# Dependency declarations of the weight-slab loads into the retired hb buffer for the last FFN down-projection

A Trainium2 kernel in raw Bass for eight cores, reviewed for correctness before it was run.

## The reference

~~~python
import math
import jax, jax.numpy as jnp
from jax import lax
import numpy as np
D_MODEL = 1024
BATCH = 8
SEQ = 2048
DEPTH = 2
N_META = 16
D_A = D_MODEL // 2
D_B = D_MODEL // 2
CONV_A_WIDTH = 31
POOL_WINDOWS = (2, 4, 8, 16)
N_POOL = len(POOL_WINDOWS)
POOL_C = D_B // N_POOL
D_IN_AB = 2 * D_A + D_B
D_C = D_MODEL
CONV_C_WIDTH = 3
D_IN_C = 3 * D_C
D_FF = 2816
CONV_F_WIDTH = 3
DEEPNORM_ALPHA = (2.0 * DEPTH) ** 0.25
DEEPNORM_BETA = (8.0 * DEPTH) ** -0.25
LN_EPS = 1e-5
N_EVEN = (DEPTH + 1) // 2
N_ODD = DEPTH // 2
kernel_name = "hybrid_conformer_pool_shortconv_encoder"
def layer_norm(x, g, b):
    x32 = x.astype(jnp.float32)
    mu = jnp.mean(x32, axis=-1, keepdims=True)
    var = jnp.mean(jnp.square(x32 - mu), axis=-1, keepdims=True)
    y = (x32 - mu) * lax.rsqrt(var + LN_EPS) * g.astype(jnp.float32) + b.astype(jnp.float32)
    return y.astype(x.dtype)
def dwconv(x, w, b):
    k = w.shape[0]
    pad = k // 2
    y = lax.conv_general_dilated(
        x, w[:, None, :].astype(x.dtype), window_strides=(1,), padding=[(pad, pad)],
        dimension_numbers=("NWC", "WIO", "NWC"), feature_group_count=x.shape[-1])
    return y + b
def multiscale_pool(u):
    bsz, length = u.shape[0], u.shape[1]
    u32 = u.astype(jnp.float32)
    csum = jnp.concatenate(
        [jnp.zeros((bsz, 1) + u.shape[2:], jnp.float32), jnp.cumsum(u32, axis=1)], axis=1)
    t = jnp.arange(length)
    outs = []
    for g, w in enumerate(POOL_WINDOWS):
        lo = jnp.clip(t - w // 2, 0, length)
        hi = jnp.clip(t + (w - w // 2), 0, length)
        s = jnp.take(csum[:, :, g], hi, axis=1) - jnp.take(csum[:, :, g], lo, axis=1)
        cnt = (hi - lo).astype(jnp.float32)
        outs.append(s / cnt[None, :, None] - u32[:, :, g])
    return jnp.stack(outs, axis=2).astype(u.dtype)
def mixer_ab(x, w_in, b_in, conv_w, conv_b, n_g, n_b, pool_w, pool_scale, w_out, b_out):
    bsz, length, _ = x.shape
    h = x @ w_in + b_in
    a_val, a_gate, u_b = jnp.split(h, [D_A, 2 * D_A], axis=-1)
    a = a_val * jax.nn.sigmoid(a_gate)
    a = dwconv(a, conv_w, conv_b)
    a = jax.nn.silu(layer_norm(a, n_g, n_b))
    p = multiscale_pool(u_b.reshape(bsz, length, N_POOL, POOL_C))
    p = jnp.einsum("blgc,gcd->blgd", p, pool_w).reshape(bsz, length, D_B) * pool_scale
    return jnp.concatenate([a, p], axis=-1) @ w_out + b_out
def mixer_c(x, w_in, b_in, conv_w, conv_b, w_out, b_out):
    h = x @ w_in + b_in
    bg, cg, v = jnp.split(h, 3, axis=-1)
    y = bg * dwconv(cg * v, conv_w, conv_b)
    return y @ w_out + b_out
def conv_glu(x, w_up, b_up, conv_w, conv_b, w_down, b_down):
    h = x @ w_up + b_up
    g, v = jnp.split(h, 2, axis=-1)
    g = dwconv(g, conv_w, conv_b)
    return (jax.nn.silu(g) * v) @ w_down + b_down
def setup_inputs(seed: int = 0) -> dict:
    key = jax.random.key(seed)
    ks = iter(jax.random.split(key, 40))
    nrm = lambda shape, s: jax.random.normal(next(ks), shape, jnp.float32) * s
    d = D_MODEL
    return {
        "x": nrm((BATCH, SEQ, d), 1.0),
        "meta_tokens": nrm((N_META, d), 1.0),
        "w_in_ab": nrm((N_EVEN, d, D_IN_AB), d ** -0.5),
        "b_in_ab": nrm((N_EVEN, D_IN_AB), 0.02),
        "conv_a_w": nrm((N_EVEN, CONV_A_WIDTH, D_A), CONV_A_WIDTH ** -0.5),
        "conv_a_b": nrm((N_EVEN, D_A), 0.02),
        "norm_a_g": 1.0 + nrm((N_EVEN, D_A), 0.05),
        "norm_a_b": nrm((N_EVEN, D_A), 0.02),
        "pool_w": nrm((N_EVEN, N_POOL, POOL_C, POOL_C), POOL_C ** -0.5),
        "pool_scale": 1.0 + nrm((N_EVEN, D_B), 0.1),
        "w_out_ab": nrm((N_EVEN, D_A + D_B, d), (D_A + D_B) ** -0.5 * DEEPNORM_BETA),
        "b_out_ab": nrm((N_EVEN, d), 0.02),
        "w_in_c": nrm((N_ODD, d, D_IN_C), d ** -0.5),
        "b_in_c": nrm((N_ODD, D_IN_C), 0.02),
        "conv_c_w": nrm((N_ODD, CONV_C_WIDTH, D_C), CONV_C_WIDTH ** -0.5),
        "conv_c_b": nrm((N_ODD, D_C), 0.02),
        "w_out_c": nrm((N_ODD, D_C, d), D_C ** -0.5 * DEEPNORM_BETA),
        "b_out_c": nrm((N_ODD, d), 0.02),
        "mix_ln_g": 1.0 + nrm((DEPTH, d), 0.05),
        "mix_ln_b": nrm((DEPTH, d), 0.02),
        "ffn_w_up": nrm((DEPTH, d, 2 * D_FF), d ** -0.5),
        "ffn_b_up": nrm((DEPTH, 2 * D_FF), 0.02),
        "ffn_conv_w": nrm((DEPTH, CONV_F_WIDTH, D_FF), CONV_F_WIDTH ** -0.5),
        "ffn_conv_b": nrm((DEPTH, D_FF), 0.02),
        "ffn_w_down": nrm((DEPTH, D_FF, d), D_FF ** -0.5 * DEEPNORM_BETA),
        "ffn_b_down": nrm((DEPTH, d), 0.02),
        "ffn_ln_g": 1.0 + nrm((DEPTH, d), 0.05),
        "ffn_ln_b": nrm((DEPTH, d), 0.02),
    }
def reference(x, meta_tokens, w_in_ab, b_in_ab, conv_a_w, conv_a_b, norm_a_g, norm_a_b,
              pool_w, pool_scale, w_out_ab, b_out_ab, w_in_c, b_in_c, conv_c_w, conv_c_b,
              w_out_c, b_out_c, mix_ln_g, mix_ln_b, ffn_w_up, ffn_b_up, ffn_conv_w,
              ffn_conv_b, ffn_w_down, ffn_b_down, ffn_ln_g, ffn_ln_b):
    bsz = x.shape[0]
    meta = jnp.broadcast_to(meta_tokens[None].astype(x.dtype), (bsz, N_META, x.shape[-1]))
    h = jnp.concatenate([meta, x], axis=1)
    for i in range(DEPTH):
        if i % 2 == 0:
            j = i // 2
            m = mixer_ab(h, w_in_ab[j], b_in_ab[j], conv_a_w[j], conv_a_b[j], norm_a_g[j],
                         norm_a_b[j], pool_w[j], pool_scale[j], w_out_ab[j], b_out_ab[j])
        else:
            j = i // 2
            m = mixer_c(h, w_in_c[j], b_in_c[j], conv_c_w[j], conv_c_b[j], w_out_c[j], b_out_c[j])
        h = layer_norm(DEEPNORM_ALPHA * h + m, mix_ln_g[i], mix_ln_b[i])
        f = conv_glu(h, ffn_w_up[i], ffn_b_up[i], ffn_conv_w[i], ffn_conv_b[i],
                     ffn_w_down[i], ffn_b_down[i])
        h = layer_norm(DEEPNORM_ALPHA * h + f, ffn_ln_g[i], ffn_ln_b[i])
    return h[:, N_META:]
~~~

## The kernel before

This version passed the check below.

Parts that the change does not touch are left out, as marked.

~~~python
import sys
import numpy as np
from contextlib import ExitStack
import concourse.bass as bass
import concourse.mybir as mybir
from concourse.bass_utils import run_bass_kernel_spmd
F32 = mybir.dt.float32
BF16 = mybir.dt.bfloat16
AF = mybir.ActivationFunctionType
ALU = mybir.AluOpType
D = 1024
NCH = 8
SEQ = 2048
NMETA = 16
T = SEQ + NMETA
TT = 344
NT = 6
HT = 3 * TT
TW = 348
CUT = {"m0": 1032, "f0": 1031, "m1": 1030, "f1": 1029}
ENDS = {"f0": 1032, "m1": 1031, "f1": 1030}
LAST = 1917
POINTS = sorted({0, TT, 2 * TT, HT + TT, HT + 2 * TT, LAST, T} | set(CUT.values()))
NSEG = len(POINTS) - 1
def out_tiles(stage):
    B = CUT[stage]
    return [(0, TT), (TT, 2 * TT), (2 * TT, B), (B, HT + TT), (HT + TT, HT + 2 * TT), (HT + 2 * TT, T)]
def in_tiles(stage):
    B = ENDS[stage]
# ... lines 30 to 33 left out
DFF = 2816
NFC = 22
ALPHA = 4.0 ** 0.25
EPS = 1e-5
HALO = 15
PVECS = [
# ... lines 40 to 44 left out
PCOL = {}
# ... lines 46 to 49 left out
NPCOL = _c
DCOL = {"hbg": 0, "hbv": 4, "ag": 8, "cc": 8 + 32, "eps": 8 + 64, "w1b": 8 + 65}
NDCOL = 8 + 65 + 44
GA_M0IN, GA_M0OUT, GA_F0UP, GA_M1IN, GA_M1OUT, GA_F1UP = 0, 6, 10, 32, 44, 48
NGA = 70
# ... lines 55 to 129 left out
class Op:
    __slots__ = ("eng", "fn", "reads", "writes", "dma", "deps", "signal", "sigval", "waits", "tag", "pos")
    def __init__(self, eng, fn, reads, writes, dma):
        self.eng, self.fn, self.reads, self.writes, self.dma = eng, fn, tuple(reads), tuple(writes), dma
        self.deps = []
        self.signal = False
        self.sigval = 0
        self.waits = []
class Sched:
    ENGS = ("pe", "act", "dve", "pool", "sp")
    def __init__(self):
        self.ops = []
        self.pending = []
        self.in_deferred = False
    def op(self, eng, fn, reads=(), writes=(), dma=None):
        touched = set(reads) | set(writes)
        if self.pending and not self.in_deferred:
# ... lines 147 to 150 left out
            if last >= 0:
                items = self.pending[:last + 1]
                del self.pending[:last + 1]
                self._run(items)
        o = Op(eng, fn, reads, writes, dma)
        o.tag = sys._getframe(1).f_lineno
        self.ops.append(o)
# ... lines 158 to 185 left out
    def analyze(self):
# ... lines 187 to 190 left out
        for o in self.ops:
# ... lines 192 to 204 left out
            for d in deps:
                if d is o or id(d) in seen:
                    continue
                seen.add(id(d))
                if d.dma is None and d.eng == "pe" and o.eng == "pe":
                    continue
                if d.dma is not None:
                    o.deps.append(d)
                else:
# ... lines 214 to 226 left out
        for o in self.ops:
            if o.dma is not None:
                cnt[o.dma] = cnt.get(o.dma, 0) + 16
                o.sigval = cnt[o.dma]
            elif o.signal:
                cnt[o.eng] = cnt.get(o.eng, 0) + 1
                o.sigval = cnt[o.eng]
        waited = {e: {} for e in self.ENGS}
        for o in self.ops:
            need = {}
            for d in o.deps:
                key = d.dma if d.dma is not None else d.eng
                if d.sigval > need.get(key, 0):
                    need[key] = d.sigval
# ... lines 241 to 246 left out
    def sem_keys(self):
        keys = []
        for o in self.ops:
            k = o.dma if o.dma is not None else (o.eng if o.signal else None)
            if k is not None and k not in keys:
                keys.append(k)
        return keys
    def emit(self, eng, handle, sems):
        for o in self.ops:
# ... lines 256 to 261 left out
            for key, v in held:
                inst.wait_op(sems[key], v, "sem-ge")
            if o.dma is not None:
                inst.then_inc(sems[o.dma], 16)
            elif o.signal:
                inst.then_inc(sems[eng], 1)
# ... lines 268 to 276 left out
def build(n_stages=4, max_ops=None):
    nc = bass.Bass("TRN2", target_bir_lowering=False, dynamic_dma_scratch_size=8192)
    S = Sched()
    es = ExitStack()
    def dram(name, shape, kind):
        return nc.dram_tensor(name, shape, F32, kind=kind).ap()
# ... lines 283 to 289 left out
    def sb(name, shape, dt):
        return es.enter_context(nc.sbuf_tensor(name, shape, dt))
    hb = sb("hb", [128, NCH, T], BF16)
    hr = sb("hr", [128, NCH, T], F32)
    HW = T - min(CUT.values())
    ARENA_E = NFC * HW
    arena = sb("arena", [128, ARENA_E], BF16)
    ringA = sb("ringA", [128, 4, 8, 256], BF16)
    RB_SLOTS = 3
    ringB = sb("ringB", [128, RB_SLOTS, NFC, 128], BF16)
    PT = sb("PT", [128, NPCOL], F32)
    DT = sb("DT", [128, NDCOL], F32)
    CT = sb("CT", [128, 128], F32)
# ... lines 303 to 310 left out
    ZZ_KEYS = [("zb", c) for c in range(NCH)] + [("zsq", c) for c in range(NCH)]
    st = sb("st", [128, 1, 2, TW], F32)
    NTF = 4
    tf = sb("tf", [128, NTF, 352], F32)
    GW = HW + 3
# ... lines 316 to 320 left out
    ps = [es.enter_context(nc.psum_tensor(f"ps{i}", [128, 512], F32)) for i in range(8)]
    def aview(off, c, w):
        return arena[:, off:off + c * w].rearrange("p (c w) -> p c w", c=c)
    AW = HT + 2 * HALO
# ... lines 325 to 330 left out
    CVW = HW + 3
# ... lines 332 to 338 left out
    RB_KEYS = [("rB", s) for s in range(RB_SLOTS)]
# ... lines 340 to 349 left out
    NGBANK = 6
# ... lines 351 to 383 left out
    def a_prefetch(upto):
        while ring["a_next"] <= min(upto, len(a_order) - 1):
# ... lines 386 to 388 left out
            S.op("pool", lambda e, s=s, g=g: e.dma_start(out=ringA[:, s], in_=wA[g], max_dma_last_dim=4096),
                 writes=[("rA", s)], dma=("dA", s))
            ring["a_next"] += 1
    def a_group(expect, ahead=3):
# ... lines 393 to 398 left out
    def b_prefetch(upto):
        while ring["b_next"] <= min(upto, len(b_order) - 1):
# ... lines 401 to 403 left out
            S.op("pool", lambda e, s=s, g=g: e.dma_start(out=ringB[:, s], in_=wB[g], max_dma_last_dim=4096),
                 writes=[("rB", s)], dma=("dB", s))
            ring["b_next"] += 1
    def b_slab(expect):
# ... lines 408 to 613 left out
    STAGES = ("m0", "f0", "m1", "f1")
    def main_ln_item(ln_idx, t, final, span=None):
# ... lines 616 to 642 left out
        def store(c0=0, c1=NCH):
            o0 = max(a, NMETA)
            S.op("sp", lambda e: e.dma_start(out=outT[:, c0:c1, o0 - NMETA:b - NMETA], in_=hr[:, c0:c1, o0:b]),
                 reads=[k for ks in keys[c0:c1] for k in ks], dma="osem")
        return dict(src=src, keys=keys, nch=NCH, n=b - a, ones=ones8, epi=epi, outs=[("hb", i) for i in segs(a, b)],
                    after=(store if final and (span is None or span[1] != T) else None))
# ... lines 649 to 678 left out
    def stage_m0(h, ph):
# ... lines 680 to 768 left out
            if True:
                if True:
                    wd = 2 ** (g + 1)
                    bA, kA = bank()
                    def taps(pe, bA=bA, g=g, wd=wd, a=a):
                        inst = None
                        ks = list(range(-(wd // 2), wd // 2))
                        for i, k in enumerate(ks):
                            c0 = col(a) + k
                            lhs = negI[:, g, :] if k == 0 else ident[:, :]
                            inst = pe.matmul(bA[:, 0:TT], lhs, ubuf[:, g, c0:c0 + TT], start=(i == 0), stop=(i == len(ks) - 1))
                        return inst
                    S.op("pe", taps, reads=["ident", "negI"] + ukeys(g), writes=[kA])
                    pb, kp = pbslot()
                    S.op("act", lambda e, bA=bA, pb=pb, wd=wd: e.activation(out=pb[:, 0:TT], in_=bA[:, 0:TT], func=AF.Identity,
                                                                           bias=0.0, scale=1.0 / wd),
                         reads=[kA], writes=[kp])
                    for edge in (0, 1):
                        if (edge == 0 and a != 0) or (edge == 1 and b != T):
                            continue
                        cb_ = g * 32 + 16 * edge
                        e0 = 0 if edge == 0 else TT - 8
                        ei = state["et"]
                        state["et"] = 1 - ei
                        et = etmp[:, ei, :]
                        ke = ("et", ei)
                        S.op("dve", lambda e, bA=bA, e0=e0, cb_=cb_, et=et: e.tensor_tensor(
                            out=et, in0=bA[:, e0:e0 + 8], in1=CT[:, cb_:cb_ + 8], op=ALU.mult),
                            reads=[kA, "CT"], writes=[ke])
                        S.op("dve", lambda e, pb=pb, e0=e0, cb_=cb_, g=g, a=a: e.tensor_tensor(
                            out=pb[:, e0:e0 + 8], in0=ubuf[:, g, col(a) + e0:col(a) + e0 + 8], in1=CT[:, cb_ + 8:cb_ + 16], op=ALU.mult),
                            reads=["CT"] + ukeys(g), writes=[kp])
                        S.op("dve", lambda e, pb=pb, e0=e0, et=et: e.tensor_tensor(
                            out=pb[:, e0:e0 + 8], in0=pb[:, e0:e0 + 8], in1=et, op=ALU.add),
                            reads=[kp, ke], writes=[kp])
                    def part2(pb=pb, kp=kp, g=g, a=a, t=t):
                        bP, kP = bank()
                        S.op("pe", lambda pe: pe.matmul(bP[:, 0:TT], poolw[:, g, :], pb[:, 0:TT], start=True, stop=True),
                             reads=[kp, "poolw"], writes=[kP])
                        S.op("act", lambda e: e.activation(out=cat[:, 4 + g, a - lo:a - lo + TT], in_=bP[:, 0:TT],
                                                             func=AF.Identity, bias=0.0, scale=pcol("pool_scale", g)),
                             reads=[kP, "PT"], writes=[("msrc", 4 + g, t), ("catmem2",)])
                    S.pe_unit()
                    return part2
        def p_lna():
            items = []
            for (a, b, t) in otiles:
                src = lambda c, a=a: ac32[:, c, a - lo:a - lo + TT]
                keys = [[("ac32", c, t)] for c in range(4)]
                def epi(c, a=a, t=t, src=src, keys=keys):
                    S.op("act", lambda e: e.activation(out=cat[:, c, a - lo:a - lo + TT], in_=src(c), func=AF.Silu,
                                                         bias=pcol("norm_a_b", c), scale=pcol("norm_a_g", c)),
                         reads=keys[c] + ["PT"] + RB_KEYS, writes=[("msrc", c, t), ("catmem",)])
                lna = dict(src=src, keys=keys, nch=4, n=TT, ones=ones4, epi=epi, outs=[("msrc", c, t) for c in range(4)],
                           xr=RB_KEYS)
                items.append(lna)
            if h == 0:
                ln_chain(items, base=1, per=7, split0=False)
            else:
                A, B, C = items
                B["alt"] = True
                C["alt"] = 3
                ln_triple(A, B, C)
        def p_out():
            scale_hr(100)
            out_proj(h, cat, GA_M0OUT, 0, final=(n_stages == 1), stride=(1 if h == 0 else 4))
        for p in ph:
            {"in": p_in, "conv": p_conv, "lna": p_lna, "out": p_out}[p]()
    def taps(buf, cb, n, w0, w2, kbuf, kcb):
        S.op("dve", lambda e: e.scalar_tensor_tensor(out=cb[:, 0:n], in0=buf[:, 0:n], scalar=w0, in1=cb[:, 0:n],
                                                     op0=ALU.mult, op1=ALU.add),
             reads=kbuf + kcb + ["PT"], writes=kcb)
        S.op("dve", lambda e: e.scalar_tensor_tensor(out=cb[:, 0:n], in0=buf[:, 2:n + 2], scalar=w2, in1=cb[:, 0:n],
                                                     op0=ALU.mult, op1=ALU.add),
             reads=kbuf + kcb + ["PT"], writes=kcb)
    def stage_ffn(l, h):
        stage = STAGES[2 * l + 1]
        otl = out_tiles(stage)[3 * h:3 * h + 3]
        itl = in_tiles(stage)[3 * h:3 * h + 3]
        lo, hi = otl[0][0], otl[2][1]
        nh = hi - lo
        tiles = [h * 3 + i for i in range(3)]
        ga0 = GA_F0UP if l == 0 else GA_F1UP
        cw = lambda k, j: pcol("ffn_conv_w", (l * 3 + k) * 22 + j)
        if l == 0 and h == 0:
            b_prefetch(RB_SLOTS - 1)
        for x in range(2):
            pad = 0 if h == 0 else nh + 1
            S.op("pool", lambda e, x=x, pad=pad: e.memset(gb2[:, x, pad:pad + 1], 0.0), writes=[("g2", x, y) for y in range(5)])
        cbs = [(cb2[:, 0, :], [("cb", 0)]), (cb2[:, 1, :], [("cb", 1)]),
               (tf.rearrange("p s w -> p (s w)"), [("tf", i) for i in range(NTF)])]
        def g_part(j, wslot, wk):
            x = j % 2
            gb = gb2[:, x, :]
            cb, kcb = cbs[j % 3]
            if h == 1:
                S.op("pool", lambda e: e.tensor_copy(out=gb[:, 0:1], in_=gsave[:, j:j + 1]),
                     reads=[("gsave", j)], writes=[("g2", x, 3)])
            for i in range(3):
                (a, b), (oa, ob) = itl[i], otl[i]
                n, no = b - a, ob - oa
                S.op("pe", lambda pe, i=i, a=a, b=b: mm_hb(pe, ps[i], wslot, 0, a, b),
                     reads=[wk] + hb_keys(a, b), writes=[("ps", i)])
                S.op("act", lambda e, i=i, a=a, n=n: e.activation(
                    out=gb[:, a - lo + 1:a - lo + 1 + n], in_=ps[i][:, 0:n], func=AF.Identity,
                    bias=pcol("ffn_b_up", l * 44 + j), scale=1.0),
                    reads=[("ps", i), "PT"], writes=[("g2", x, i)])
                S.op("act", lambda e, i=i, oa=oa, no=no: e.activation(
                    out=cb[:, oa - lo:oa - lo + no], in_=ps[i][:, 0:no], func=AF.Identity,
                    bias=dcol("w1b", l * 22 + j), scale=cw(1, j)),
                    reads=[("ps", i), "PT", "DT"], writes=kcb)
                S.pe_unit()
            if j:
                silu(j - 1)
            taps(gb, cb, nh, cw(0, j), cw(2, j), [("g2", x, y) for y in range(5)], kcb)
            if h == 0:
                S.op("pool", lambda e: e.tensor_copy(out=gsave[:, j:j + 1], in_=gb[:, nh:nh + 1]),
                     reads=[("g2", x, 2)], writes=[("gsave", j)])
        def silu(j):
            cb, kcb = cbs[j % 3]
            S.op("act", lambda e: e.activation(out=cb[:, 0:nh], in_=cb[:, 0:nh], func=AF.Silu),
                 reads=kcb, writes=kcb)
        def v_part(j, wslot, wk):
            cb, kcb = cbs[j % 3]
            for i in range(3):
                a, b = otl[i]
                n = b - a
                S.op("pe", lambda pe, i=i, a=a, b=b: mm_hb(pe, ps[3 + i], wslot, 128, a, b),
                     reads=[wk] + hb_keys(a, b), writes=[("ps", 3 + i)])
                S.op("dve", lambda e, i=i, a=a, n=n: e.scalar_tensor_tensor(
                    out=hid[:, j, a - lo:a - lo + n], in0=ps[3 + i][:, 0:n],
                    scalar=pcol("ffn_b_up", l * 44 + 22 + j), in1=cb[:, a - lo:a - lo + n],
                    op0=ALU.add, op1=ALU.mult),
                    reads=[("ps", 3 + i), "PT"] + kcb, writes=[("hid", j, tiles[i])])
                S.pe_unit()
        final = (n_stages == 2 * l + 2)
        prev = None
        for j in range(NFC):
            cur = a_group(ga0 + j, ahead=2)
            g_part(j, *cur)
            if prev is not None:
                v_part(j - 1, *prev)
                a_prefetch(a_use["i"] + 2)
            prev = cur
            if final and h == 1 and j == 1:
                b_prefetch(b_use["i"] + RB_SLOTS - 1)
            if final and h == 1 and j in (6, 12, 20):
                slab_load(l, {6: 3, 12: 4, 20: 5}[j])
        silu(NFC - 1)
        v_part(NFC - 1, *prev)
        if final and h == 1:
            final_down(l, lo, tiles)
            return
        for oc in range(8):
            wslot, wk = b_slab(l * 8 + oc)
            for i, t in enumerate(tiles):
                a, b = otl[i]
                n = b - a
                bk, kb = bank()
                def down(pe, k0, k1, bk=bk, a=a, n=n, wslot=wslot):
                    inst = None
                    for kc in range(k0, k1):
                        inst = pe.matmul(bk[:, 0:n], wslot[:, kc, :], hid[:, kc, a - lo:a - lo + n],
                                         start=(kc == 0), stop=(kc == NFC - 1))
                    return inst
                cuts = [0, NFC - 1, NFC] if oc == 0 else [0, NFC]
                for k0, k1 in zip(cuts, cuts[1:]):
                    S.op("pe", lambda pe, k0=k0, k1=k1, down=down: down(pe, k0, k1),
                         reads=[wk] + [("hid", kc, t) for kc in range(k0, k1)], writes=[kb])
                S.op("dve", lambda e, bk=bk, oc=oc, a=a, b=b, n=n: e.tensor_tensor(out=hr[:, oc, a:b], in0=bk[:, 0:n],
                                                                                   in1=hr[:, oc, a:b], op=ALU.add),
                     reads=[kb] + hr_keys(oc, a, b), writes=hr_keys(oc, a, b))
                S.pe_unit()
        ln_chain([main_ln_item(2 * l + 1, t, final) for t in tiles], stride=(4 if h == 0 else 1))
    HB_LO, HB_HI = 0, CUT["f1"]
    def slab_pieces(oc):
        if oc < 6:
            blocks = [(HB_LO, q) for q in range((oc - 3) * 22, min(64, (oc - 2) * 22))]
        else:
            blocks = [(HB_HI, q) for q in range((oc - 6) * 22, (oc - 5) * 22)]
        return blocks
    def slab_tile(oc, kc):
        blocks = slab_pieces(oc)
        if kc >= len(blocks):
            return ringA[:, (len(a_order) - 4) % 4, 0, (kc - len(blocks)) * 128:(kc - len(blocks) + 1) * 128]
        off, q = blocks[kc]
        x = off + (q % 8) * 128
        return hb[:, q // 8, x:x + 128]
    def slab_load(l, oc):
        blocks = slab_pieces(oc)
        g = l * 8 + oc
        cut = CUT["f1"]
        region = [("hb", i) for i in (segs(0, cut) if oc < 6 else segs(cut, T))]
        k0 = 0
        while k0 < len(blocks):
            off, q = blocks[k0]
            n = min(8 - q % 8, len(blocks) - k0)
            x = off + (q % 8) * 128
            S.op("pool", lambda e, k0=k0, n=n, q=q, x=x: e.dma_start(
                out=hb[:, q // 8, x:x + n * 128].rearrange("p (k m) -> p k m", k=n), in_=wB[g, :, k0:k0 + n, :]),
                writes=[("fB", oc, k0)] + (region if k0 == 0 else []), reads=([] if k0 == 0 else region), dma=("dF", oc))
            k0 += n
        if k0 < NFC:
            s_ = (len(a_order) - 4) % 4
            S.op("pool", lambda e, k0=k0: e.dma_start(
                out=ringA[:, s_, 0, 0:(NFC - k0) * 128].rearrange("p (k m) -> p k m", k=NFC - k0), in_=wB[g, :, k0:NFC, :]),
                writes=[("fB", oc, k0), ("rA", s_)], dma=("dF", oc))
    def final_down(l, lo, tiles):
        for oc in (6, 7):
            slab_load(l, oc)
        st_t = out_tiles(STAGES[2 * l + 1])[3:6]
        spans = [st_t[0], st_t[1], (st_t[2][0], LAST), (LAST, T)]
        ring = [b_slab(l * 8 + oc) for oc in range(3)]
        S.flush()
        bg = []
        def step(n):
            for _ in range(min(n, len(bg))):
                bg.pop(0)()
        for (a, b) in spans:
            n = b - a
            it = main_ln_item(2 * l + 1, None, True, span=(a, b))
            pre = ln_prelude_ops(it)
            ht = [tiles[i] for i in range(3) if st_t[i][0] < b and a < st_t[i][1]]
            for oc in range(8):
                bk, kb = bank()
                if oc < 3:
                    wt, wk = (lambda kc, oc=oc: ring[oc][0][:, kc, :]), [ring[oc][1]]
                else:
                    wt, wk = (lambda kc, oc=oc: slab_tile(oc, kc)), \
                        [("fB", oc, k) for k in range(NFC)]
                def down(pe, bk=bk, a=a, n=n, wt=wt):
                    inst = None
                    for kc in range(NFC):
                        inst = pe.matmul(bk[:, 0:n], wt(kc), hid[:, kc, a - lo:a - lo + n],
                                         start=(kc == 0), stop=(kc == NFC - 1))
                    return inst
                S.op("pe", down, reads=wk + [("hid", kc, t) for kc in range(NFC) for t in ht], writes=[kb])
                step(2)
                S.op("dve", lambda e, bk=bk, oc=oc, a=a, b=b, n=n: e.tensor_tensor(
                    out=hr[:, oc, a:b], in0=bk[:, 0:n], in1=hr[:, oc, a:b], op=ALU.add),
                    reads=[kb] + hr_keys(oc, a, b), writes=hr_keys(oc, a, b))
                pre[oc]()
            step(100)
            p0, A, B, C = ln_pieces(it, split=True)
            bg.extend(p0.parts)
            for k in range(NCH + 2):
                def run(k=k, A=A, B=B, C=C):
                    if k < NCH:
                        A[k]()
                    if 0 <= k - 1 < NCH:
                        B[k - 1]()
                    if 0 <= k - 2 < NCH:
                        C[k - 2]()
                bg.append(run)
        step(100)
    def stage_m1(h):
        otl = out_tiles("m1")[3 * h:3 * h + 3]
        itl = in_tiles("m1")[3 * h:3 * h + 3]
        lo, hi = otl[0][0], otl[2][1]
        nh = hi - lo
        if h == 0:
            S.op("pool", lambda e: e.memset(cvb[:, :, 0:1], 0.0),
                 writes=[("cv", j, "pad") for j in range(8)] + [("hid", kc, t) for kc in range(NFC) for t in range(NT)])
        else:
            S.op("pool", lambda e: e.memset(cvb[:, :, nh + 1:nh + 2], 0.0), writes=[("cv", j, "pad") for j in range(8)])
            S.op("pool", lambda e: e.tensor_copy(out=cvb[:, :, 0:1], in_=gsave[:, 0:8].rearrange("p (c w) -> p c w", w=1)),
                 reads=[("gsave", j) for j in range(8)], writes=[("cv", j, "pad") for j in range(8)])
        tiles = [h * 3 + i for i in range(3)]
        def cv_unit(j, wslot, wk):
            for i in range(3):
                a, b = itl[i]
                n = b - a
                bc, kc_ = bank()
                bv, kv = bank()
                S.op("pe", lambda pe, bc=bc, a=a, b=b: mm_hb(pe, bc, wslot, 0, a, b), reads=[wk] + hb_keys(a, b), writes=[kc_])
                S.op("pe", lambda pe, bv=bv, a=a, b=b: mm_hb(pe, bv, wslot, 128, a, b), reads=[wk] + hb_keys(a, b), writes=[kv])
                vb, kvb = tfslot()
                def finish(bc=bc, kc_=kc_, bv=bv, kv=kv, vb=vb, kvb=kvb, n=n, i=i, a=a):
                    S.op("act", lambda e: e.activation(out=vb[:, 0:n], in_=bv[:, 0:n], func=AF.Identity,
                                                       bias=pcol("b_in_c", 16 + j), scale=1.0),
                         reads=[kv, "PT"], writes=[kvb])
                    S.op("dve", lambda e: e.scalar_tensor_tensor(
                        out=cvb[:, j, a - lo + 1:a - lo + 1 + n], in0=bc[:, 0:n], scalar=pcol("b_in_c", 8 + j), in1=vb[:, 0:n],
                        op0=ALU.add, op1=ALU.mult),
                        reads=[kc_, kvb, "PT"], writes=[("cv", j, i)])
                finish()
                S.pe_unit()
        def m1_taps(j):
            x = j % 2
            cb, kcb = cb2[:, x, :], ("cb", x)
            kcv = [("cv", j, y) for y in (0, 1, 2, "pad")]
            S.op("act", lambda e: e.activation(out=cb[:, 0:nh], in_=cvb[:, j, 1:nh + 1], func=AF.Identity,
                                               bias=pcol("conv_c_b", j), scale=pcol("conv_c_w", 8 + j)),
                 reads=kcv + ["PT"], writes=[kcb])
            taps(cvb[:, j, :], cb, nh, pcol("conv_c_w", j), pcol("conv_c_w", 16 + j), kcv, [kcb])
        def b_unit(j, jl, wslot, wk):
            x = j % 2
            cb, kcb = cb2[:, x, :], ("cb", x)
            for i, t in enumerate(tiles):
                a, b = otl[i]
                n = b - a
                bB, kB = bank()
                def one(bB=bB, kB=kB, a=a, b=b, n=n, t=t):
                    S.op("pe", lambda pe: mm_hb(pe, bB, wslot, jl * 128, a, b), reads=[wk] + hb_keys(a, b), writes=[kB])
                    S.op("dve", lambda e: e.scalar_tensor_tensor(
                        out=ybuf[:, j, a - lo:a - lo + n], in0=bB[:, 0:n], scalar=pcol("b_in_c", j), in1=cb[:, a - lo:a - lo + n],
                        op0=ALU.add, op1=ALU.mult),
                        reads=[kB, kcb, "PT"], writes=[("msrc", j, t)])
                one()
                S.pe_unit()
        for ii in range(4):
            for jl in range(2):
                wslot, wk = a_group(GA_M1IN + 2 * ii + jl)
                cv_unit(2 * ii + jl, wslot, wk)
                if jl == 0:
                    m1_taps(2 * ii)
            wslot, wk = a_group(GA_M1IN + 8 + ii)
            b_unit(2 * ii, 0, wslot, wk)
            m1_taps(2 * ii + 1)
            b_unit(2 * ii + 1, 1, wslot, wk)
        if h == 0:
            S.op("pool", lambda e: e.tensor_copy(out=gsave[:, 0:8].rearrange("p (c w) -> p c w", w=1), in_=cvb[:, :, nh:nh + 1]),
                 reads=[("cv", j, 2) for j in range(8)], writes=[("gsave", j) for j in range(8)])
        out_proj(h, ybuf, GA_M1OUT, 2, final=(n_stages == 3), stride=(1 if h == 0 else 4))
    S.op("sp", lambda e: e.dma_start(out=PT[:, :], in_=pt_d[:, :]), writes=["PT"], dma="s_pt")
    S.op("sp", lambda e: e.dma_start(out=CT[:, :], in_=ctab_d[:, 128:256]), writes=["CT"], dma="s_ct")
    for t in range(NT):
        a, b = t * TT, (t + 1) * TT
        pass
    S.op("pool", lambda e: e.dma_start(out=ident[:, :], in_=ctab_d[:, 0:128]), writes=["ident"], dma="s_id")
    XS = HT + HALO
    for c in range(NCH):
        S.op("pool", lambda e, c=c: e.dma_start(out=hb[:, c, 0:XS], in_=xT[:, c, 0:XS], max_dma_last_dim=4096),
             writes=[("hbc", c, 0)], dma=("s_xb", c))
    a_prefetch(0)
    for c in range(NCH):
        S.op("pool", lambda e, c=c: e.dma_start(out=hb[:, c, XS:T], in_=xT[:, c, XS:T], max_dma_last_dim=4096),
             writes=[("hbc", c, 1)], dma=("s_xb2", c))
        if c == 3:
            a_prefetch(1)
    S.op("pool", lambda e: e.dma_start(out=poolw[:, :, :], in_=poolw_d[:, :, :]), writes=["poolw"], dma="s_pw")
    for t in range(NT):
        a, b = t * TT, (t + 1) * TT
        S.op("sp", lambda e, a=a, b=b: e.dma_start(out=hr[:, :, a:b], in_=xT[:, :, a:b]),
             reads=[("hbc", NCH - 1, 1)], writes=[k for c in range(NCH) for k in hr_keys(c, a, b)], dma=("s_x", t))
    a_prefetch(3)
    S.op("dve", lambda e: e.memset(ones8[:, :], 1.0 / 1024.0), writes=["ones"])
    S.op("dve", lambda e: e.memset(ones4[:, :], 1.0 / 512.0), writes=["ones"])
    S.op("dve", lambda e: e.memset(DT[:, DCOL["eps"]:DCOL["eps"] + 1], EPS), writes=["DT"])
    for g in range(4):
        S.op("dve", lambda e, g=g: e.tensor_scalar(out=negI[:, g, :], in0=ident[:, :], scalar1=-float(2 ** (g + 1) - 1),
                                                    scalar2=None, op0=ALU.mult),
             reads=["ident"], writes=["negI"])
    cv_ = PCOL["b_in_ab"]
    S.op("dve", lambda e: e.tensor_scalar(out=DT[:, DCOL["hbg"]:DCOL["hbg"] + 4], in0=PT[:, cv_ + 4:cv_ + 8], scalar1=0.5,
                                           scalar2=None, op0=ALU.mult), reads=["PT"], writes=["DT"])
    S.op("dve", lambda e: e.tensor_scalar(out=DT[:, DCOL["hbv"]:DCOL["hbv"] + 4], in0=PT[:, cv_:cv_ + 4], scalar1=0.5,
                                           scalar2=None, op0=ALU.mult), reads=["PT"], writes=["DT"])
    ln_defs = [("mix_ln_g", "mix_ln_b", 0, "ffn_b_down", 0), ("ffn_ln_g", "ffn_ln_b", 0, "b_out_c", 0),
               ("mix_ln_g", "mix_ln_b", 8, "ffn_b_down", 8)]
    for i, (gn, bn, off, nn, noff) in enumerate(ln_defs):
        g0, b0, n0 = PCOL[gn] + off, PCOL[bn] + off, PCOL[nn] + noff
        S.op("dve", lambda e, i=i, g0=g0: e.tensor_scalar(out=DT[:, DCOL["ag"] + i * 8:DCOL["ag"] + i * 8 + 8], in0=PT[:, g0:g0 + 8],
                                                          scalar1=ALPHA, scalar2=None, op0=ALU.mult), reads=["PT"], writes=["DT"])
        S.op("dve", lambda e, i=i, b0=b0, n0=n0: e.scalar_tensor_tensor(out=DT[:, DCOL["cc"] + i * 8:DCOL["cc"] + i * 8 + 8],
                                                                        in0=PT[:, b0:b0 + 8], scalar=ALPHA, in1=PT[:, n0:n0 + 8],
                                                                        op0=ALU.mult, op1=ALU.add), reads=["PT"], writes=["DT"])
    for l in range(2):
        w1, up, cbi = PCOL["ffn_conv_w"] + (l * 3 + 1) * 22, PCOL["ffn_b_up"] + l * 44, PCOL["ffn_conv_b"] + l * 22
        d0 = DCOL["w1b"] + l * 22
        S.op("dve", lambda e, w1=w1, up=up, d0=d0: e.tensor_tensor(out=DT[:, d0:d0 + 22], in0=PT[:, w1:w1 + 22],
                                                                   in1=PT[:, up:up + 22], op=ALU.mult),
             reads=["PT"], writes=["DT"])
        S.op("dve", lambda e, cbi=cbi, d0=d0: e.tensor_tensor(out=DT[:, d0:d0 + 22], in0=DT[:, d0:d0 + 22],
                                                              in1=PT[:, cbi:cbi + 22], op=ALU.add),
             reads=["PT", "DT"], writes=["DT"])
    stage_m0(0, ["in", "conv", "lna"])
    stage_m0(1, ["in"])
    stage_m0(0, ["out"])
    stage_m0(1, ["conv", "lna", "out"])
    if n_stages >= 2:
        stage_ffn(0, 0)
        stage_ffn(0, 1)
    if n_stages >= 3:
        stage_m1(0)
        stage_m1(1)
    if n_stages >= 4:
        stage_ffn(1, 0)
        stage_ffn(1, 1)
    S.flush()
    if max_ops is not None:
        del S.ops[max_ops:]
    n_out = sum(1 for o in S.ops if o.dma == "osem")
    if n_out:
        S.op("sp", lambda e: e.wait_ge(SEMS["osem"], 16 * n_out), reads=[], writes=[])
    S.analyze()
    SEMS = {}
    for k in S.sem_keys():
        SEMS[k] = es.enter_context(nc.semaphore("s_" + "_".join(str(x) for x in (k if isinstance(k, tuple) else (k,)))))
    with nc.Block() as block:
        @block.tensor
# ... lines 1170 to 1185 left out
_CACHE = {}
# ... lines 1187 to 1201 left out
~~~

## The change

The final FFN half streams down-projection slabs 3 to 7 into parts of `hb` that are no longer needed, several DMA pieces per slab, all issued from the Pool queue. The first piece of a slab claims the whole `hb` region and so waits for its last users. The change drops the region read from the later pieces, so they follow the first piece in queue order without waiting for its transfer to finish. This removes a DMA round trip from each slab load and lets the pieces overlap.

~~~diff
--- before.py
+++ after.py
@@ -965,9 +965,9 @@
             n = min(8 - q % 8, len(blocks) - k0)
             x = off + (q % 8) * 128
             S.op("pool", lambda e, k0=k0, n=n, q=q, x=x: e.dma_start(
                 out=hb[:, q // 8, x:x + n * 128].rearrange("p (k m) -> p k m", k=n), in_=wB[g, :, k0:k0 + n, :]),
-                writes=[("fB", oc, k0)] + (region if k0 == 0 else []), reads=([] if k0 == 0 else region), dma=("dF", oc))
+                writes=[("fB", oc, k0)] + (region if k0 == 0 else []), dma=("dF", oc))
             k0 += n
         if k0 < NFC:
             s_ = (len(a_order) - 4) % 4
             S.op("pool", lambda e, k0=k0: e.dma_start(
~~~

## The check

The check is the build for the chip, then a run in the instruction-level simulator with its race detector on. The run must end, and the outputs must be finite and agree with the reference within bounds. The ways it can end:

A. it passes
B. a data race: two accesses to the same memory (SBUF, PSUM or DRAM) that nothing orders, a PSUM bank conflict among them
C. a semaphore race: a wait that different increments can meet, or an increment or clear that is not ordered with a wait and can change what the wait sees
D. deadlock or hang: instructions wait on each other for ever, whether the build finds the cycle, the simulator stops, or the run times out
E. NaN or inf turns up in an output or on the way
F. wrong values: finite, but they differ from the reference by more than the check allows
G. a read of memory that was never written or still holds another tile's data, or an access out of bounds
H. the build refuses the kernel: no space, an operand or instruction that the hardware rules do not allow, or a check of the builder such as low-precision accumulation
I. the chip stops the program with an error

## The review, before the run

**What the dropped reads did.** Piece 0 writes every region key, so it becomes the last writer of the region. Each later `hb` piece read the region and therefore waited for piece 0's completion, `("dF", oc)` >= 16. Those reads also made the next slab's piece 0, which writes the same region, depend on every piece of the preceding slab.

**Data hazards on `hb` (safe).** For slabs 3 to 5, `hb` columns 0..1028 are last read by the matmuls of `stage_ffn(1, 0)`. Slab 3's piece 0 carries that PE dependency. Later pieces follow it in Pool program order, and a DMA's wait is held by the issuing sequencer, so they cannot start early. Slabs 6 and 7 use columns from 1029 on after the last `v_part`, in the same way.

Pieces are disjoint. Slab 3 takes q 0..21, slab 4 takes 22..43 and slab 5 takes 44..63. Slabs 6 and 7 take 0..43 at offset 1029, and 1029+1024 = 2053 <= 2064.

**Deferred LN work (safe).** Piece 0 still touches the region keys, so pending items whose `outs` contain them run first.

**Consumers (safe).** `down` reads `("fB", oc, k)` for all k. The largest `sigval` is the slab's total, so PE waits for 48 or 64, a value only the complete set can reach.

**ringA tail of slab 5 (safe).** Its `("rA", s_)` write is unchanged and still waits for the slot's readers.

**Semaphore counts (least trusted).** All pieces of one slab share the semaphore `("dF", oc)`. The line `cnt[o.dma] = cnt.get(o.dma, 0) + 16` gives them cumulative values:
- Slab 3: q 0..7, 8..15, 16..21, so 16, 32, 48.
- Slab 4: n = 2, 8, 8, 4, so 16..64.
- Slab 5: n = 4, 8, 8 plus the ringA tail, so 16..64.
- Slab 6: three pieces, 48. Slab 7: four pieces, 64.

Before the change, piece 1 waited for 16 while only piece 0 was in flight, which is unambiguous. The next slab's piece 0 depended on the writer and on all later pieces as readers. Its `need` was the full total, 48 after slab 3.

After the change, slab 4's piece 0 writes the region whose last writer is slab 3's piece 0, with no readers in between. `if d.dma is not None: o.deps.append(d)` keeps this write-after-write dependency even though both are on Pool. `need[("dF", 3)]` is therefore 16. Pool has not waited on that semaphore before, so the wait should be emitted.

By slab 7's wait for `("dF", 6)` >= 16, three DMAs, each adding 16, have been issued with nothing ordering their completions. Piece 1's or piece 2's increments, or a mixture, can bring the count to 16 before slab 6's piece 0 has landed.

Slab 5 likewise waits for `("dF", 4)` >= 16 among four pieces, and slab 7 for `("dF", 6)` >= 16. The last is the tightest: `for oc in (6, 7)` issues slab 6's three pieces and then the wait at once.

The Trainium skill's page "DMA: Bandwidth & Descriptors" says DMAs on one queue may complete out of order, and that two in flight on one semaphore can satisfy a partial wait together. The wait value 16 therefore does not identify piece 0.

The data would still be right, because the slabs are disjoint and PE waits for totals. A numeric comparison would not show it, but a detector that checks which increments can meet a wait should. The other loads avoid the pattern with one semaphore per transfer or ring slot (`("s_xb", c)`, `("dA", s)`), and `osem` is waited for only at its total.

**Remaining doubt.** It could pass if the detector treats Pool-queue DMAs as completing in order, or if the elided part of `analyze` drops the dependency.

**Numerics, shapes and deadlock.** Addresses, dtypes and matmul order are unchanged. The dependency edits only remove or lower waits, so no cycle is added.

A 19%, B 5%, C 71%, D 1%, E 0.5%, F 1%, G 1%, H 1%, I 0.5%.

Forecast: C.

## The result

The version failed with a semaphore race.

~~~text
SemaphoreRace: Pool (I-16308) waits for semaphore $141 s_dF_6 >= 16, which can be met by Pool (I-16305) (incremented it to 16) and also by Pool (I-16307) (incremented it to 48): on hardware the wait may pass after either.
~~~

## The repair

A later version passed the same check. Against the failing version:

~~~diff
--- before.py
+++ after.py
@@ -960,19 +960,19 @@
         cut = CUT["f1"]
         region = [("hb", i) for i in (segs(0, cut) if oc < 6 else segs(cut, T))]
         k0 = 0
         while k0 < len(blocks):
             off, q = blocks[k0]
             n = min(8 - q % 8, len(blocks) - k0)
             x = off + (q % 8) * 128
             S.op("pool", lambda e, k0=k0, n=n, q=q, x=x: e.dma_start(
                 out=hb[:, q // 8, x:x + n * 128].rearrange("p (k m) -> p k m", k=n), in_=wB[g, :, k0:k0 + n, :]),
-                writes=[("fB", oc, k0)] + (region if k0 == 0 else []), dma=("dF", oc))
+                writes=[("fB", oc, k0)] + (region if k0 == 0 and oc in (3, 6) else []), dma=("dF", oc))
             k0 += n
         if k0 < NFC:
             s_ = (len(a_order) - 4) % 4
             S.op("pool", lambda e, k0=k0: e.dma_start(
                 out=ringA[:, s_, 0, 0:(NFC - k0) * 128].rearrange("p (k m) -> p k m", k=NFC - k0), in_=wB[g, :, k0:NFC, :]),
                 writes=[("fB", oc, k0), ("rA", s_)], dma=("dF", oc))
     def final_down(l, lo, tiles):
         for oc in (6, 7):
             slab_load(l, oc)
~~~

## Why

**The fault.** `slab_load` gives every piece of a slab the same semaphore, `dma=("dF", oc)`. Piece 0 alone writes the `region` keys. Before the change the later `hb` pieces (not slab 5's ringA tail) read `region`, and the change deletes `reads=([] if k0 == 0 else region)`.

Those reads made these pieces wait for piece 0. They also made the next slab on the same columns, whose piece 0 writes `region`, depend on all pieces of the preceding slab. With them gone, the last recorded access to `region` before slab 7 is the write by slab 6's piece 0. Slab 7's piece 0 still carries `(region if k0 == 0 else [])`, so it has a write-after-write dependency on slab 6's piece 0 and on nothing else in slab 6. `if d.dma is not None:` followed by `o.deps.append(d)` keeps the dependency although both are on Pool.

**The arithmetic.** Slab 6 covers q 0 to 21. `n = min(8 - q % 8, len(blocks) - k0)` gives 8, 8 and 6, so three DMAs. `cnt[o.dma] = cnt.get(o.dma, 0) + 16` assigns them 16, 32 and 48.

With the reads in place, slab 7's first piece needed the largest value, 48, which only the complete set can reach. Without them it needs 16. Piece 0 is meant to supply that 16, but pieces 1 and 2 are already issued on the same semaphore with no wait between them.

This agrees with the message. I-16305 brings `s_dF_6` to 16, I-16307 brings it to 48, and I-16308 waits for `>= 16`. Three pieces in a row followed by the wait before slab 7's first piece fit the ids from I-16305 to I-16308, because `for oc in (6, 7)` issues the slabs one after the other. The tool's point is that the value 16 does not say which piece has finished.

**The repair.** The line that matters is `writes=[("fB", oc, k0)] + (region if k0 == 0 and oc in (3, 6) else [])`. Slabs 4, 5 and 7 no longer touch `region`, so their first pieces have no dependency on an earlier slab's piece 0. The partial wait on `("dF", 6)` is not generated, nor those on `("dF", 3)` and `("dF", 4)`. It is the only changed line, and the deleted reads stay deleted.

It is a cure rather than a silencing. The removed wait protected no bytes of `hb`, since slabs 6 and 7 fill disjoint blocks of `hb`, as do 3, 4 and 5. What does need protection is the overwriting of `hb` after its last matmul readers. Slabs 3 and 6, the first users of their column ranges, still claim `region` and depend on those readers. The others follow on Pool in program order. PE still reads `("fB", oc, k)` for all k and so waits for each slab's total.

**Not settled.** By the same reasoning slab 4 would wait for `("dF", 3) >= 16` and slab 5 for `("dF", 4) >= 16`. The message names only `s_dF_6`. Whether the checker objected to the others, or had a reason to accept them, is not shown. Restoring the full dependency is known to pass from the version before. Raising the wait to the slab's total by some other means was not run.

## On a chip

Probably only the checker objects. The Trainium skill's page "DMA: Bandwidth & Descriptors" says that increments from two DMAs in flight on one semaphore can satisfy a wait early, so the wait could pass before piece 0 lands; by the code this merely starts slab 7's load sooner, into blocks of `hb` disjoint from slab 6's, while PE still waits for the full totals. No chip run is shown.

## The review in hindsight

The review forecast C and reached it by the right step. It followed the deleted reads past the pieces of one slab to the next slab's piece 0, and found that the need fell from the total to `need[("dF", 3)]` = 16.

It then applied the same count to slab 7 and called it the tightest case: "issues slab 6's three pieces and then the wait at once." That is the semaphore and the threshold in the message. It also kept data and semaphore apart, noting that the blocks are disjoint and that a numeric comparison would not show the fault.

Its claim that slabs 4 and 5 have a wait for 16 too follows from the printed lines, but the run confirms only slab 7.

## What to carry to other kernels

When a dependency is dropped from DMAs that share one semaphore, recompute the wait value of every later op that inherited it, including the next group's. A wait for less than the total of the DMAs in flight on that semaphore, with nothing ordering their completions, does not identify any one of them. Check whether each such wait asks for the total, or whether each transfer has its own semaphore. Before declaring no dependency at all, check that the bytes are disjoint and that an earlier instruction on the same issuing queue already holds the wait for the previous users of those bytes: the queue orders the issue of DMAs, not their completion.
